# A change to a kernel

A Trainium2 kernel in raw Bass for eight cores. Each change is traced through the code before it is run; then its result is given, and at the end why.

## The inputs

From the reference program:

~~~python
D_MODEL = 1024
BATCH = 8
SEQ = 2048
DEPTH = 1
CTX_LEN = 256
GRID_W = 64
CHUNK = 64
EPS = 1e-6
RET_HEADS = 4
RET_DK = 256
RET_DV = 512
RET_QK = RET_HEADS * RET_DK
RET_V = RET_HEADS * RET_DV
ROPE_THETA = 10000.0
ROPE_FREQS = RET_DK // 4
SSD_INNER = 2 * D_MODEL
SSD_HEADDIM = 64
SSD_HEADS = SSD_INNER // SSD_HEADDIM
SSD_GROUPS = 8
SSD_HPG = SSD_HEADS // SSD_GROUPS
SSD_STATE = 128
SSD_BC = SSD_GROUPS * SSD_STATE
SSD_CONV_W = 5
SSD_CONV_DIM = SSD_INNER + 2 * SSD_BC
SSD_NORM_GROUP = SSD_INNER // SSD_GROUPS
N_BRANCH = 2
IN_SIZES = (RET_QK, RET_QK, RET_V, RET_V, SSD_INNER, SSD_CONV_DIM, 2 * SSD_HEADS, N_BRANCH * D_MODEL)
IN_OFFSETS = tuple(int(o) for o in np.cumsum(IN_SIZES)[:-1])
IN_DIM = int(sum(IN_SIZES))
def setup_inputs(seed: int = 0) -> dict:
    key = jax.random.key(seed)
    ks = jax.random.split(key, 20)
    nrm = lambda k, shape, scale: jax.random.normal(k, shape, jnp.float32) * scale
    x = nrm(ks[0], (BATCH, SEQ, D_MODEL), 1.0)
    c = nrm(ks[1], (BATCH, D_MODEL), 1.0)
    ctx = nrm(ks[2], (BATCH, CTX_LEN, D_MODEL), 1.0)
    c_ctx = nrm(ks[3], (D_MODEL,), 1.0)
    w_mod = nrm(ks[4], (DEPTH, D_MODEL, 3 * D_MODEL), 0.5 * D_MODEL ** -0.5)
    b_mod = nrm(ks[5], (DEPTH, 3 * D_MODEL), 0.02)
    norm_pre_w = 1.0 + nrm(ks[6], (DEPTH, D_MODEL), 0.02)
    norm_post_w = 1.0 + nrm(ks[7], (DEPTH, D_MODEL), 0.02)
    w_in = nrm(ks[8], (DEPTH, D_MODEL, IN_DIM), D_MODEL ** -0.5)
    gamma0 = 1.0 - 2.0 ** (-5.0 - np.arange(RET_HEADS))
    ret_decay = (jnp.asarray(np.log(gamma0 / (1.0 - gamma0)), jnp.float32)[None, None, :]
                 + nrm(ks[9], (DEPTH, 2, RET_HEADS), 0.1))
    ret_gn_w = 1.0 + nrm(ks[10], (DEPTH, RET_V), 0.02)
    ssd_conv_w = nrm(ks[11], (DEPTH, SSD_CONV_W, SSD_CONV_DIM), SSD_CONV_W ** -0.5)
    ssd_conv_b = nrm(ks[12], (DEPTH, SSD_CONV_DIM), 0.02)
    dt0 = jnp.exp(jax.random.uniform(ks[13], (DEPTH, 2, SSD_HEADS), jnp.float32,
                                     float(np.log(1e-3)), float(np.log(1e-1))))
    ssd_dt_bias = dt0 + jnp.log(-jnp.expm1(-dt0))
    ssd_a_log = jnp.log(jax.random.uniform(ks[14], (DEPTH, 2, SSD_HEADS), jnp.float32, 1.0, 16.0))
    ssd_D = 1.0 + nrm(ks[15], (DEPTH, SSD_HEADS), 0.1)
    ssd_norm_w = 1.0 + nrm(ks[16], (DEPTH, SSD_INNER), 0.02)
    w_ret_o = nrm(ks[17], (DEPTH, RET_V, D_MODEL), RET_V ** -0.5)
    w_ssd_o = nrm(ks[18], (DEPTH, SSD_INNER, D_MODEL), SSD_INNER ** -0.5)
    w_out = nrm(ks[19], (DEPTH, D_MODEL, D_MODEL), D_MODEL ** -0.5)
    return {'x': x, 'c': c, 'ctx': ctx, 'c_ctx': c_ctx, 'w_mod': w_mod, 'b_mod': b_mod,
            'norm_pre_w': norm_pre_w, 'norm_post_w': norm_post_w, 'w_in': w_in,
            'ret_decay': ret_decay, 'ret_gn_w': ret_gn_w, 'ssd_conv_w': ssd_conv_w,
            'ssd_conv_b': ssd_conv_b, 'ssd_dt_bias': ssd_dt_bias, 'ssd_a_log': ssd_a_log,
            'ssd_D': ssd_D, 'ssd_norm_w': ssd_norm_w, 'w_ret_o': w_ret_o, 'w_ssd_o': w_ssd_o,
            'w_out': w_out}
~~~

## The kernel

This version passes the check below. Parts that the changes do not touch are left out, as marked.

~~~python
import numpy as np
import ml_dtypes
from contextlib import ExitStack
import concourse.bass as bass
import concourse.mybir as mybir
from concourse.bass_utils import run_bass_kernel_spmd
F32 = mybir.dt.float32
BF16 = mybir.dt.bfloat16
AF = mybir.ActivationFunctionType
ALU = mybir.AluOpType
EPS = 1e-6
NTOK = 2304
NCTX = 256
NLAT = 2048
V_NPW, V_BMOD, V_CONVW, V_CONVB, V_GNW, V_SNW, NV = 0, 8, 32, 192, 224, 240, 256
R_NPOST, R_BG, R_D, R_DTB, R_ALOG, R_RDEC, NR = 0, 1024, 2048, 2080, 2144, 2208, 2216
RS = 2048
C_TRI, C_L, C_ONES, NC_SSD = 0, 256, 512, 640
class Counts:
    def __init__(self, nc, stack, table):
# ... lines 21 to 27 stand in the diff
        name = self.AGAIN.get(name, name)
        if name not in self.sems:
            self.sems[name] = self.stack.enter_context(self.nc.semaphore("s_" + name))
            self.n[name] = 0
        return self.sems[name], name
    def step(self, name, *key):
        s, b = self.base(name)
        self.n[b] += 1
        self.seen[(name,) + key] = (name, self.n[b])
        return s, 1
    def dma(self, name, *key):
        s, b = self.base(name)
        self.n[b] += 16
        self.seen[(name,) + key] = (name, self.n[b])
        return s, 16
    def at(self, name, *key):
        return self.sem(name), self.table.get((name,) + key, (name, 1))[1]
    def slot(self, name, slot, *key):
        s, b = self.base(name + str(slot))
        self.n[b] += 16
        self.seen[(name,) + key] = (name + str(slot), self.n[b])
        return s, 16
    def landed(self, name, *key):
        got = self.table.get((name,) + key, (name + "0", 1))
        return self.sem(got[0]), got[1]
def emit_program(table):
    nc = bass.Bass("TRN2", target_bir_lowering=False)
    def din(name, shape, dt=F32):
        return nc.dram_tensor(name, list(shape), dt, kind="ExternalInput").ap()
    x_d = din("x", [NLAT, 1024])
    ctx_d = din("ctx", [NCTX, 1024])
    cct_d = din("cct", [128, 16])
    w_mod_d = din("w_mod", [1024, 3072])
    w_in_d = din("w_in", [1024, 14400])
    w_ret_o_d = din("w_ret_o", [2048, 1024])
    w_ssd_o_d = din("w_ssd_o", [2048, 1024])
    w_out_d = din("w_out", [1024, 1024])
    vecs_d = din("vecs", [128, NV])
    rows_d = din("rows", [1, NR])
    identb_d = din("identb", [128, 128], BF16)
    ropet_d = din("ropet", [128, 2 * NLAT])
    dlt_d = din("dlt", [128, 512])
    io_d = din("io", [128, 512])
    erc_d = din("erc", [47, 4096], BF16)
    ko_d = din("ko", [128, 4])
    ssdc_d = din("ssdc", [128, NC_SSD])
    negm_d = din("negm", [128, 1024], BF16)
    identf_d = din("identf", [128, 128])
    out_d = nc.dram_tensor("out", [NLAT, 1024], F32, kind="ExternalOutput").ap()
    gt_d = nc.dram_tensor("gt_scr", [1, 1024], F32, kind="Internal").ap()
    EC_d = nc.dram_tensor("ec_scr", [8, 16, 2, 4, 128], F32, kind="Internal").ap()
    XA_d = nc.dram_tensor("xa_scr", [3, 64, NLAT], BF16, kind="Internal").ap()
    YA_d = nc.dram_tensor("ya_scr", [3, 64, NLAT], BF16, kind="Internal").ap()
    yrT_d = nc.dram_tensor("yrT_scr", [2048, NLAT], BF16, kind="Internal").ap()
    ysT_d = nc.dram_tensor("ysT_scr", [2048, NLAT], BF16, kind="Internal").ap()
    w_in_v = w_in_d.rearrange("(kc p) n -> p kc n", p=128)
    w_mod_v = w_mod_d.rearrange("(kc p) n -> p kc n", p=128)
    pe, dve, act, pool, sp = nc.tensor, nc.vector, nc.scalar, nc.gpsimd, nc.sync
    engines = (("pe", pe), ("dve", dve), ("act", act), ("pool", pool), ("sp", sp))
    with ExitStack() as st:
        ct = Counts(nc, st, table)
        uid = [0]
        def sb(name, shape, dt, stack=st):
            uid[0] += 1
            return stack.enter_context(nc.sbuf_tensor("s%d_%s" % (uid[0], name), list(shape), dt))
        ps_all = st.enter_context(nc.psum_tensor("ps_all", [128, 4096], F32))
        def bank(i, n=1):
            return ps_all[:, i * 512:(i + n) * 512]
        def join(label):
            for name, e in engines:
                if name != "sp":
# ... lines 99 to 111 left out
        shf = sb("shf", [128, 8, 2], F32)
# ... lines 113 to 116 left out
        def stage_h(ph):
            wst = [sb("wst0_%d" % i, [128, 8, 256], F32, ph) for i in range(2)]
            rowsb = sb("rowsb", [128, 2048], F32, ph)
            Gt = sb("Gt0", [128, 1024], F32, ph)
            cct = sb("cct", [128, 8, 2], F32, ph)
            scc = sb("scc", [128, 8, 2], F32, ph)
            sccrep = sb("sccrep", [128, 8, 128], F32, ph)
            modv = sb("modv", [128, 24, 2], F32, ph)
# ... lines 125 to 132 left out
            def on_sp():
# ... lines 134 to 138 left out
                for u in range(12):
                    if u >= 2:
                        sp.wait_ge(*ct.at("modmm", u - 2))
                    sp.dma_start(out=wst[u % 2][:], in_=w_mod_v[:, :, u * 256:(u + 1) * 256]).then_inc(*ct.slot("wmod", u % 2, u))
                for t in range(18):
                    src = ctx_d[t * 128:(t + 1) * 128, :] if t < 2 else x_d[(t - 2) * 128:(t - 1) * 128, :]
                    if t >= 3:
                        sp.wait_ge(*ct.at("xb", t - 3))
                    sp.dma_start(out=xt[t % 3][:], in_=src).then_inc(*ct.slot("xin", t % 3, t))
                sp.wait_ge(*ct.at("gt", 1))
                sp.dma_start(out=gt_d[:, :], in_=Gt[0:1, :]).then_inc(*ct.dma("gtst", 0))
                for j in range(2):
                    sp.dma_start(out=ropet[:, j, :], in_=ropet_d[:, j * NLAT:(j + 1) * NLAT]).then_inc(*ct.dma("ropet", j))
            def on_pe():
                pe.wait_ge(*ct.at("sccrep", 0))
                for u in range(12):
                    pe.wait_ge(*ct.landed("wmod", u))
# ... lines 156 to 160 left out
                    if u >= 8:
                        for kc in range(8):
                            ins = pe.matmul(ps_gate[:, (u - 8) * 256:(u - 7) * 256], lhsT=sccrep[:, kc, :], rhs=wst[u % 2][:, kc, :],
# ... lines 164 to 172 left out
            def on_act():
# ... lines 174 to 179 left out
                for t in range(18):
                    act.wait_ge(*ct.landed("xin", t))
# ... lines 182 to 186 left out
            def on_dve():
                dve.wait_ge(*ct.at("scc", 0))
                dve.tensor_copy(out=sccrep[:], in_=scc[:, :, 0:1].broadcast_to([128, 8, 128])).then_inc(*ct.step("sccrep", 0))
                dve.wait_ge(*ct.at("nlg", 1))
                dve.tensor_scalar(out=lg[:], in0=nlg[:], scalar1=-1.0, scalar2=None, op0=ALU.mult)
                dve.wait_ge(*ct.at("aexp", 0))
                dve.tensor_scalar(out=Aneg[:], in0=Aneg[:], scalar1=-1.0, scalar2=None, op0=ALU.mult)
                dve.wait_ge(*ct.at("modmm", 11))
                dve.tensor_tensor(out=modv[:], in0=ps_mod.rearrange("p (a b) -> p a b", b=2),
                                  in1=vecs[:, V_BMOD:V_BMOD + 24].unsqueeze(2).broadcast_to([128, 24, 2]), op=ALU.add).then_inc(*ct.step("modv", 0))
                dve.tensor_tensor(out=Gt[:], in0=ps_gate, in1=rowsb[:, 1024:2048], op=ALU.add).then_inc(*ct.step("gt", 0))
                dve.wait_ge(*ct.at("modv", 0))
                dve.scalar_tensor_tensor(out=sc1[:], in0=modv[:, 8:16, :], scalar=1.0,
                                         in1=vecs[:, V_NPW:V_NPW + 8].unsqueeze(2).broadcast_to([128, 8, 2]),
                                         op0=ALU.add, op1=ALU.mult)
                dve.tensor_copy(out=shf[:], in_=modv[:, 0:8, :]).then_inc(*ct.step("shf", 0))
                dve.wait_ge(*ct.at("gt", 0))
                dve.tensor_tensor(out=Gt[:], in0=Gt[:], in1=rowsb[:, 0:1024], op=ALU.mult).then_inc(*ct.step("gt", 1))
                dve.wait_ge(*ct.at("shf", 0))
                for t in range(18):
# ... lines 207 to 212 left out
                    dve.tensor_scalar(out=xb[t % 2][:], in0=xt[t % 3][:], scalar1=rs[:, t:t + 1], scalar2=None, op0=ALU.mult).then_inc(*ct.step("xb", t))
                    dve.wait_ge(*ct.at("xtr", t))
                    for kc in range(8):
                        ins = dve.tensor_scalar(out=hT[:, kc, t * 128:(t + 1) * 128], in0=pst[t % 2][:, kc * 128:(kc + 1) * 128],
                                                scalar1=sc1[:, kc, which:which + 1], scalar2=shf[:, kc, which:which + 1], op0=ALU.mult, op1=ALU.add)
                    ins.then_inc(*ct.step("hT", t))
            def on_pool():
                pool.wait_ge(*ct.at("xb", 8))
                for u in range(4):
                    c0 = (1024, 0, 2048, 4096)[u]
                    pool.dma_start(out=wR[u][:], in_=w_in_v[:, :, c0:c0 + (256 if u < 2 else 512)]).then_inc(*ct.slot("wr", u, 0, u))
# ... lines 224 to 228 left out
        def stage_r(ph):
# ... lines 230 to 278 left out
            def on_sp():
# ... lines 280 to 282 left out
                for h in range(4):
                    for c in range(8):
# ... lines 285 to 287 left out
                        sp.dma_start(out=dst, in_=yT[n % 2][:]).then_inc(*ct.slot("yst", n % 2, n))
                sp.wait_ge(*ct.landed("yst", 30))
                sp.wait_ge(*ct.landed("yst", 31))
            def on_pe():
# ... lines 292 to 296 left out
                def k_context(h):
                    ps = begin(("kc", h))
                    pe.wait_ge(*ct.landed("wr", h, 0))
# ... lines 300 to 304 left out
                def kq(kind, h, b):
                    if kind == "q":
                        pe.wait_ge(*ct.landed("wr", h, 1))
# ... lines 308 to 316 left out
                def vg(kind, h, t):
# ... lines 318 to 320 left out
                    if t == 0:
                        pe.wait_ge(*ct.landed("wr", h, 2 if kind == "v" else 3))
# ... lines 323 to 411 left out
                for h in range(4):
                    k_transposes(h, 0)
                    for s in range(9):
                        if s < 8:
                            if s == 0:
                                pe.wait_ge(*ct.landed("wr", h, 1))
# ... lines 418 to 537 left out
            def on_dve():
                def mask(h):
                    dve.wait_ge(*ct.at("t1", h))
                    dve.scalar_tensor_tensor(out=Th[h % 2][:], in0=dlt[:], scalar=nlg[:, h:h + 1], in1=Th[h % 2][:],
                                             op0=ALU.mult, op1=ALU.max).then_inc(*ct.step("mx", h))
                def rope(kind, h, b, t):
# ... lines 544 to 548 left out
                    for j in range(2):
                        tab = ropet[:, j, tok(b)]
                        if kind == "k":
                            ins = dve.tensor_tensor(out=rt[n % 2][:, 2 * t + j, :], in0=ubank(u), in1=tab, op=ALU.mult)
                        else:
                            ins = dve.scalar_tensor_tensor(out=rt[n % 2][:, 2 * t + j, :], in0=ubank(u), scalar=1.0 / 16.0, in1=tab, op0=ALU.mult, op1=ALU.mult)
                        ins.then_inc(*ct.step("rm", kind, h, b, 2 * t + j))
                def back_update(h, s):
# ... lines 557 to 562 left out
                    else:
                        dve.wait_ge(*ct.at("Sb", h, s - 1))
                        dve.scalar_tensor_tensor(out=S32[:], in0=S32[:], scalar=g256[:, 4 + h:5 + h], in1=bank(b0, 2), op0=ALU.mult, op1=ALU.add).then_inc(*ct.step("sbu", h, s))
                def fwd_update(h, c):
# ... lines 567 to 570 left out
                    else:
                        dve.wait_ge(*ct.at("Sf", h, c))
                        dve.scalar_tensor_tensor(out=S32[:], in0=S32[:], scalar=g256[:, h:h + 1], in1=bank(2, 2), op0=ALU.mult, op1=ALU.add).then_inc(*ct.step("sfu", h, c))
                def masked(h, c):
# ... lines 575 to 581 left out
                    dve.tensor_tensor(out=Mr[c % 2][:].rearrange("p a b -> p (a b)"), in0=bank(4), in1=Th[h % 2][:], op=ALU.mult).then_inc(*ct.step("M", h, c))
                def scaled_q(h, c):
# ... lines 584 to 591 left out
                    dve.tensor_tensor(out=Qs[c % 2][:], in0=QT[:, :, c * 256:(c + 1) * 256].unsqueeze(1).broadcast_to([128, 2, 2, 256]),
                                      in1=rfb[h % 2][:].unsqueeze(2).broadcast_to([128, 2, 2, 256]), op=ALU.mult).then_inc(*ct.step("Qs", h, c))
                def y_out(h, c, it):
                    n = h * 8 + c
                    dve.wait_ge(*ct.at("ytr", h, c, it))
                    if it == 0 and n >= 2:
                        dve.wait_ge(*ct.landed("yst", n - 2))
# ... lines 599 to 607 left out
                for h in range(4):
# ... lines 609 to 615 left out
                    for c in range(8):
# ... lines 617 to 631 left out
                        dve.scalar_tensor_tensor(out=nmr[c % 2][:], in0=mv[c % 2][:, :, 0], scalar=-1.0, in1=rstd[c % 2][:],
                                                 op0=ALU.mult, op1=ALU.mult).then_inc(*ct.step("nmr", h, c))
# ... lines 634 to 641 left out
            def on_pool():
                def weights(h, u):
# ... lines 644 to 646 left out
                    pool.dma_start(out=wR[u][:], in_=w_in_v[:, :, c0:c0 + (256 if u < 2 else 512)]).then_inc(*ct.slot("wr", u, h, u))
                def rope_sums(kind, h, b):
# ... lines 649 to 653 left out
                    pool.tensor_tensor(out=dst[:, 1, t0:t0 + 512], in0=rt[n % 2][:, 1, :], in1=rt[n % 2][:, 2, :], op=ALU.add).then_inc(*ct.step("rsum", kind, h, b, 1))
# ... lines 655 to 660 left out
                for h in range(4):
# ... lines 662 to 665 left out
                    for c in range(8):
# ... lines 667 to 669 left out
                        pool.tensor_scalar(out=rstd[c % 2][:], in0=mv[c % 2][:, :, 1], scalar1=EPS, scalar2=None, op0=ALU.add).then_inc(*ct.step("veps", h, c))
                        pool.wait_ge(*ct.at("veps", h, c))
                        pool.tensor_tensor(out=rstd[c % 2][:], in0=rstd[c % 2][:], in1=mhalf[:], op=ALU.pow).then_inc(*ct.step("rstd", h, c))
                        for it in range(2):
# ... lines 674 to 679 left out
                            pool.tensor_tensor(out=yg[it][:], in0=yn[it][:], in1=Gs[(2 * c + it) % 4][:], op=ALU.mult).then_inc(*ct.step("yg", h, c, it))
# ... lines 681 to 698 left out
        def stage_p(ph):
# ... lines 700 to 737 left out
            def on_pe():
                pe.wait_ge(*ct.landed("wdt", 0))
# ... lines 740 to 765 left out
            def on_act():
# ... lines 767 to 786 left out
                for s in (1, 2):
                    act.wait_ge(*ct.at("res", "A", s))
                    act.activation(out=spA[s][:], in_=rA[:], func=AF.Copy).then_inc(*ct.step("spl", "A", s))
                    act.wait_ge(*ct.at("res", "Y", s))
                    act.activation(out=spY[s][:], in_=rY[:], func=AF.Copy).then_inc(*ct.step("spl", "Y", s))
            def on_dve():
                for b, (t0, t1) in enumerate(((0, 8), (8, 16), (16, 18))):
                    dve.wait_ge(*ct.at("dtmm", t1 - 1))
                    dve.tensor_tensor(out=xd[:, t0:t1, :], in0=bank(b)[:, 0:(t1 - t0) * 64].rearrange("p (a b) -> p a b", b=64),
                                      in1=rowss[:, R_DTB - RS:R_DTB - RS + 64].unsqueeze(1).broadcast_to([128, t1 - t0, 64]), op=ALU.add).then_inc(*ct.step("xdt", b))
                dve.wait_ge(*ct.at("xdt", 2))
                dve.scalar_tensor_tensor(out=ee[:].rearrange(flat), in0=xd[:].rearrange(flat), scalar=-1.0, in1=xd[:].rearrange(flat),
                                         op0=ALU.mult, op1=ALU.min).then_inc(*ct.step("nab", 0))
                dve.wait_ge(*ct.at("sp2", 0))
                dve.scalar_tensor_tensor(out=dt[:].rearrange(flat), in0=xd[:].rearrange(flat), scalar=0.0, in1=ee[:].rearrange(flat),
                                         op0=ALU.max, op1=ALU.add).then_inc(*ct.step("dts", 0))
                dve.wait_ge(*ct.at("dts", 0))
                dve.tensor_tensor(out=aa[:], in0=dt[:], in1=Aneg[:].unsqueeze(1).broadcast_to([128, 18, 64]), op=ALU.mult).then_inc(*ct.step("aa", 0))
                dve.tensor_scalar(out=lnd[:].rearrange(flat), in0=dt[:].rearrange(flat), scalar1=1e-37, scalar2=None, op0=ALU.max).then_inc(*ct.step("lnd", 0))
                for d in range(2):
                    dve.wait_ge(*ct.at("wrx", d, 1))
                    dve.tensor_tensor(out=wall[:, d, :, :], in0=wr[:, d, :, :], in1=dt[:, :, d * 32:(d + 1) * 32], op=ALU.mult)
# ... lines 809 to 817 left out
                for s in (1, 2):
                    dve.wait_ge(*ct.at("spl", "A", s - 1))
                    if s == 2:
                        dve.wait_ge(*ct.at("res", "A", 1))
                    dve.tensor_tensor(out=rA[:], in0=(AT if s == 1 else rA)[:], in1=spA[s - 1][:], op=ALU.subtract).then_inc(*ct.step("res", "A", s))
                    dve.wait_ge(*ct.at("spl", "Y", s - 1))
                    if s == 2:
                        dve.wait_ge(*ct.at("res", "Y", 1))
                    dve.tensor_tensor(out=rY[:], in0=(YT if s == 1 else rY)[:], in1=spY[s - 1][:], op=ALU.subtract).then_inc(*ct.step("res", "Y", s))
            def on_pool():
                pool.dma_start(out=wdt[:], in_=w_in_v[:, :, 12288:12352]).then_inc(*ct.slot("wdt", 0, 0))
# ... lines 829 to 835 left out
        def stage_s(ph):
# ... lines 837 to 902 left out
            def on_sp():
                def quad(m):
# ... lines 905 to 907 left out
                    for d in range(2):
                        r0 = d * 32 + g * 4
                        sp.dma_start(out=ER[32 * d:32 * d + 3, m % 2, :, :], in_=XA_d[:, r0:r0 + 4, q * 512:(q + 1) * 512]).then_inc(*ct.slot("erow", m % 2, m, "x", d))
                        for s in range(3):
                            sp.dma_start(out=EL[32 * d + 3 + 4 * s:32 * d + 7 + 4 * s, m % 2, :], in_=YA_d[s, r0:r0 + 4, q * 512:(q + 1) * 512]).then_inc(*ct.slot("erow", m % 2, m, s, d))
                def ec_load(n):
                    if n >= 2:
                        sp.wait_ge(*ct.at("Cs", (n - 2) // 16, (n - 2) % 16))
                    sp.dma_start(out=ecb[n % 2][:].rearrange("p d r i -> p (d r i)"),
                                 in_=EC_d[n // 16, n % 16, :, :, :].rearrange("(o d) r i -> o (d r i)", o=1).partition_broadcast(128)).then_inc(*ct.slot("ecl", n % 2, n))
                def y_store(g, p):
                    n = g * 8 + p
                    sp.wait_ge(*ct.at("fin", g, p))
                    sp.dma_start(out=ysT_d[g * 256:(g + 1) * 256, p * 256:(p + 1) * 256].rearrange("(fc p) t -> p fc t", p=128), in_=ysT[n % 2][:]).then_inc(*ct.slot("ysd", n % 2, n))
# ... lines 922 to 941 left out
                for n in (62, 63):
                    sp.wait_ge(*ct.landed("ysd", n))
            def on_pe():
# ... lines 945 to 949 left out
                def project(u):
# ... lines 951 to 953 left out
                    if b == 0:
                        pe.wait_ge(*ct.landed("ws", g, k))
# ... lines 956 to 958 left out
                def z_unit(u):
                    ps = begin(u)
                    g, blk, fc = u[1:]
                    if blk == 0 and fc == 0:
                        pe.wait_ge(*ct.landed("ws", g, 4))
# ... lines 964 to 966 left out
                def exponents(g, c):
                    m = g * 4 + c // 4
                    for d in range(2):
# ... lines 970 to 973 left out
                        if c % 4 == 0 and d == 0:
                            pe.wait_ge(*ct.landed("erow", m, 2, 1))
# ... lines 976 to 1180 left out
            def on_dve():
                def tap(g, k, kk):
                    wk = vecs[:, V_CONVW + kk * 32 + chan(g, k):V_CONVW + kk * 32 + chan(g, k) + 1]
                    u = 0 if k < 3 else 260
                    if kk == 0:
# ... lines 1186 to 1190 left out
                        dve.tensor_scalar(out=acc[:, u:2308], in0=raw[k % 2][:, u:2308], scalar1=wk, scalar2=None, op0=ALU.mult).then_inc(*ct.step("tap", g, k, 0))
                    else:
                        dve.wait_ge(*ct.at("tap", g, k, kk - 1))
                        dve.scalar_tensor_tensor(out=acc[:, u:2308], in0=raw[k % 2][:, u + kk:2308 + kk], scalar=wk, in1=acc[:, u:2308],
                                                 op0=ALU.mult, op1=ALU.add).then_inc(*ct.step("tap", g, k, kk))
                def masked(g, c):
# ... lines 1197 to 1202 left out
                    dve.tensor_tensor(out=Ms[c % 2][:].rearrange("p d r i -> p (d r) i"), in0=bank(4 + c % 2)[:, 0:128].unsqueeze(1).broadcast_to([128, 8, 128]),
                                      in1=Dec[c % 2][:].rearrange("p d (r i) -> p (d r) i", r=4), op=ALU.mult).then_inc(*ct.step("Ms", g, c))
                def gated(g, p):
# ... lines 1206 to 1213 left out
                    dve.tensor_tensor(out=e2[p % 2][:], in0=bank(2 + p % 2).rearrange("p (q t) -> p q t", q=2), in1=szT[:, :, p * 256:(p + 1) * 256], op=ALU.mult).then_inc(*ct.step("zm", g, p))
                def finish(g, p):
                    n = g * 8 + p
                    dve.wait_ge(*ct.at("rb", g, p))
                    if n >= 2:
                        dve.wait_ge(*ct.landed("ysd", n - 2))
                    dve.tensor_tensor(out=ysT[n % 2][:], in0=e2[p % 2][:], in1=rb[p % 2][:].unsqueeze(1).broadcast_to([128, 2, 256]), op=ALU.mult).then_inc(*ct.step("fin", g, p))
                def chain(g, s):
# ... lines 1222 to 1230 left out
                    dve.tensor_tensor(out=T32[:].rearrange("p d (r q) -> p d r q", q=64), in0=S32[(s - 1) % 2][:].rearrange("p d (r q) -> p d r q", q=64),
                                      in1=ET[:, s, :, g * 4:(g + 1) * 4].unsqueeze(3).broadcast_to([128, 2, 4, 64]), op=ALU.mult).then_inc(*ct.step("smul", g, s))
                    dve.wait_ge(*ct.at("smul", g, s))
                    dve.wait_ge(*ct.at("smm", g, s))
                    dve.tensor_tensor(out=S32[s % 2][:].rearrange("p d q -> p (d q)"), in0=T32[:].rearrange("p d q -> p (d q)"), in1=bank(s % 2), op=ALU.add).then_inc(*ct.step("sadd", g, s))
# ... lines 1236 to 1256 left out
            def on_pool():
                def weights(g, k):
# ... lines 1259 to 1262 left out
                    c0 = 8192 + chan(g, k) * 128 if k < 4 else 6144 + g * 256
                    pool.dma_start(out=(wx[k] if k < 4 else wz)[:], in_=w_in_v[:, :, c0:c0 + (128 if k < 4 else 256)]).then_inc(*ct.slot("ws", k, g, k))
                def scaled_c(g, c):
                    n = g * 16 + c
                    pool.wait_ge(*ct.landed("ecl", n))
                    if c >= 2:
                        pool.wait_ge(*ct.at("ymm", g, c - 2))
                    elif g > 0:
                        pool.wait_ge(*ct.at("ymm", g - 1, 14 + c))
                    if c == 0:
                        pool.wait_ge(*ct.at("conv", g, 3))
                    u0 = ytok(2 + c)
                    pool.tensor_tensor(out=Cs[c % 2][:].rearrange("p d r i -> p (d r) i"), in0=CT[:, u0:u0 + 128].unsqueeze(1).broadcast_to([128, 8, 128]),
                                       in1=ecb[n % 2][:].rearrange("p d r i -> p (d r) i"), op=ALU.mult).then_inc(*ct.step("Cs", g, c))
                def skip_weights(g):
                    if g > 0:
                        pool.wait_ge(*ct.at("ymm", g - 1, 15))
                        pool.wait_ge(*ct.at("Scopy", g - 1, 16))
                    else:
                        pool.wait_ge(*ct.at("sconst", 2))
                    dDt = S32[1][:].rearrange("p d (r i) -> p (d r) i", i=128)
                    pool.tensor_tensor(out=dDt, in0=identf[:].unsqueeze(1).broadcast_to([128, 4, 128]),
                                       in1=rowss[:, R_D - RS + g * 4:R_D - RS + g * 4 + 4].unsqueeze(2).broadcast_to([128, 4, 128]), op=ALU.mult).then_inc(*ct.step("dDx", g, 0))
                    pool.wait_ge(*ct.at("dDx", g, 0))
                    pool.tensor_copy(out=dD[:, 0, :, :], in_=dDt).then_inc(*ct.step("dDx", g, 1))
                    pool.wait_ge(*ct.at("dDx", g, 1))
                    pool.tensor_tensor(out=dD[:, 1, :, :], in0=dDt, in1=dD[:, 0, :, :], op=ALU.subtract).then_inc(*ct.step("dD", g))
                def weighted_x(g, s):
                    if s >= 4:
                        pool.wait_ge(*ct.at("smm", g, s - 4))
                    f, b = s, bwd_tiles[s]
                    for t in (f, b):
                        pool.wait_ge(*ct.at("xbev", g, max(i for i, pr in enumerate(pairs) if t in pr)))
                    for d, t in ((0, f), (1, b)):
                        ins = pool.tensor_tensor(out=xw[s % 4][:, d, :].rearrange("p (r q) -> p r q", q=64), in0=XB[:, t, 0:256].rearrange("p (r q) -> p r q", q=64),
                                                 in1=wall[:, d, t, g * 4:(g + 1) * 4].unsqueeze(2).broadcast_to([128, 4, 64]), op=ALU.mult)
                    ins.then_inc(*ct.step("xw", g, s))
                for k in (0, 1, 4, 2, 3):
                    weights(0, k)
                pool.memset(EL[:], 1.0).then_inc(*ct.step("el1", 0))
                pool.memset(onesb[:], 1.0)
                pool.memset(epsc[:], EPS).then_inc(*ct.step("epsc", 0))
                for rv in raw:
                    for (p0, p1) in ((0, 2), (258, 262), (2310, 2312)):
                        ins = pool.memset(rv[:, p0:p1], 0.0)
                ins.then_inc(*ct.step("pad", 0))
                for G in range(-1, 8):
                    for c in range(16):
                        if G >= 0 and c < 15:
                            scaled_c(G, c + 1)
                        if c % 4 == 1:
                            weights(G + 2, c // 4)
                        if c == 2 and G >= 0:
                            weights(G + 1, 4)
                    if G == 7:
                        break
                    skip_weights(G + 1)
                    for s in range(17):
                        weighted_x(G + 1, s)
                    scaled_c(G + 1, 0)
            on_sp()
            on_pe()
            on_act()
            on_dve()
            on_pool()
        def stage_o(ph):
            mT = sb("mT", [128, 8, NLAT], BF16, ph)
            yB = sb("yB", [128, 4, 16, 512], BF16, ph)
            wo = [sb("wo%d" % i, [128, 16, 256], BF16, ph) for i in range(2)]
            wg = [sb("wg%d" % i, [128, 8, 256], BF16, ph) for i in range(2)]
            wf = sb("wf", [128, 8, 1024], BF16, ph)
# ... lines 1334 to 1341 stand in the diff
            def unit(n, tb, f):
                return n * 8 + tb * 2 + f
            def on_sp():
                def y_load(br, tb):
                    if br == 1:
                        sp.wait_ge(*ct.at("oo", unit(3, tb, 1)))
                    sp.dma_start(out=yB[:, tb, :, :], in_=(yrT_d if br == 0 else ysT_d)[:, tb * 512:(tb + 1) * 512].rearrange("(kc p) t -> p kc t", p=128)).then_inc(*ct.slot("yb", tb, br, tb))
                def w_stage(n, q):
                    i = n * 8 + q
                    if i >= 2:
                        sp.wait_ge(*ct.at("wcast", i - 2))
                    src = (w_ret_o_d if n < 4 else w_ssd_o_d).rearrange("(kc p) n -> p kc n", p=128)[:, q * 2:q * 2 + 2, (n % 4) * 256:(n % 4 + 1) * 256]
                    sp.dma_start(out=wst[i % 2][:], in_=src).then_inc(*ct.slot("wst", i % 2, i))
                y_load(0, 0)
                for q in range(8):
                    w_stage(0, q)
                for tb in range(1, 4):
                    y_load(0, tb)
                sp.wait_ge(*ct.at("gtst", 0))
                sp.dma_start(out=Gt[:], in_=gt_d[0:1, :].partition_broadcast(128)).then_inc(*ct.dma("gtl", 0))
                for n in range(1, 5):
                    for q in range(8):
                        w_stage(n, q)
                for tb in range(4):
                    y_load(1, tb)
                for n in range(5, 8):
# ... lines 1368 to 1382 stand in the diff
                    for tb in range(4):
                        for f in range(2):
                            u = unit(n, tb, f)
                            if u >= 2:
                                pe.wait_ge(*ct.at("om", u - 2))
                            if tb == 0 and f == 0:
                                pe.wait_ge(*ct.landed("wgl", n))
                            for kc in range(8):
                                ins = pe.matmul(bank(2 + u % 2), lhsT=wg[n % 2][:, kc, f * 128:(f + 1) * 128], rhs=hT[:, kc, 256 + tb * 512:256 + (tb + 1) * 512],
                                                start=(kc == 0), stop=(kc == 7))
                            ins.then_inc(*ct.step("og", u))
                            if tb == 0 and f == 0:
                                pe.wait_ge(*ct.at("wcast", n * 8 + 7))
                            if n % 4 == 0 and f == 0:
                                pe.wait_ge(*ct.landed("yb", n // 4, tb))
                            for kc in range(16):
                                ins = pe.matmul(bank(u % 2), lhsT=wo[n % 2][:, kc, f * 128:(f + 1) * 128], rhs=yB[:, tb, kc, :], start=(kc == 0), stop=(kc == 15))
                            ins.then_inc(*ct.step("oo", u))
                pe.wait_ge(*ct.landed("wfl", 0))
                for t in range(16):
                    po = bank(4 + 2 * (t % 2), 2)
                    if t % 4 == 0:
                        pe.wait_ge(*ct.at("madd", unit(7, t // 4, 1)))
                    if t >= 2:
                        pe.wait_ge(*ct.at("scl", t - 2))
                    for half in range(2):
                        for kc in range(8):
                            ins = pe.matmul(po[:, half * 512:(half + 1) * 512], lhsT=mT[:, kc, t * 128:(t + 1) * 128], rhs=wf[:, kc, half * 512:(half + 1) * 512],
                                            start=(kc == 0), stop=(kc == 7))
                    ins.then_inc(*ct.step("of_mm", t))
            def on_act():
                def weights(n, q):
                    i = n * 8 + q
                    act.wait_ge(*ct.landed("wst", i))
                    if q == 0 and n >= 2:
                        act.wait_ge(*ct.at("oo", unit(n - 2, 3, 1)))
                    fac = V_GNW if n < 4 else V_SNW
                    for j in range(2):
                        kc = q * 2 + j
                        ins = act.activation(out=wo[n % 2][:, kc, :], in_=wst[i % 2][:, j, :], func=AF.Identity,
                                             scale=vecs[:, fac + kc:fac + kc + 1])
                    ins.then_inc(*ct.step("wcast", i))
                for q in range(8):
                    weights(0, q)
                for n in range(8):
                    for tb in range(4):
                        for f in range(2):
                            u = unit(n, tb, f)
                            act.wait_ge(*ct.at("og", u))
                            if u >= 2:
                                act.wait_ge(*ct.at("om", u - 2))
                            act.activation(out=sg[u % 2][:], in_=bank(2 + u % 2), func=AF.Sigmoid).then_inc(*ct.step("sg", u))
                        if n < 7 and tb < 2:
                            for q in range(4 * tb, 4 * tb + 4):
                                weights(n + 1, q)
                for t in range(16):
                    po = bank(4 + 2 * (t % 2), 2)
                    act.wait_ge(*ct.at("of_mm", t))
                    if t > 0:
                        act.wait_ge(*ct.at("frc", t - 1))
                    for half in range(2):
                        if t + half > 0:
                            act.wait_ge(*ct.at("fsq", t - (half == 0), 1 - half))
                        act.activation(out=junk[:], in_=po[:, half * 512:(half + 1) * 512], func=AF.Square, accum_out=ssf[:, half:half + 1]).then_inc(*ct.step("fsq", t, half))
                    act.wait_ge(*ct.at("fsum", t))
                    act.activation(out=ssf[:, 3:4], in_=ssf[:, 2:3], func=AF.Sqrt, scale=1.0 / 1024.0, bias=EPS).then_inc(*ct.step("frt", t))
            def on_dve():
                for n in range(8):
                    for tb in range(4):
                        for f in range(2):
                            u = unit(n, tb, f)
                            dve.wait_ge(*ct.at("oo", u))
                            dve.wait_ge(*ct.at("sg", u))
                            if n < 4:
                                dve.tensor_tensor(out=mT[:, n * 2 + f, tb * 512:(tb + 1) * 512], in0=bank(u % 2), in1=sg[u % 2][:], op=ALU.mult).then_inc(*ct.step("om", u))
                            else:
                                if u >= 34:
                                    dve.wait_ge(*ct.at("madd", u - 2))
                                dve.tensor_tensor(out=tm[u % 2][:], in0=bank(u % 2), in1=sg[u % 2][:], op=ALU.mult).then_inc(*ct.step("om", u))
                dve.wait_ge(*ct.at("gtl", 0))
                for t in range(16):
                    po = bank(4 + 2 * (t % 2), 2)
                    dve.wait_ge(*ct.at("fsq", t, 1))
                    if t > 0:
                        dve.wait_ge(*ct.at("frt", t - 1))
                    dve.tensor_tensor(out=ssf[:, 2:3], in0=ssf[:, 0:1], in1=ssf[:, 1:2], op=ALU.add).then_inc(*ct.step("fsum", t))
                    dve.wait_ge(*ct.at("frt", t))
                    if t > 0:
# ... lines 1471 to 1479 stand in the diff
                        pool.wait_ge(*ct.at("og", unit(n - 2, 3, 1)))
                    c0 = 12352 + n * 256
                    pool.dma_start(out=wg[n % 2][:], in_=w_in_v[:, :, c0:c0 + 256]).then_inc(*ct.slot("wgl", n % 2, n))
                for n in range(2):
                    gate_weights(n)
                for n in range(8):
                    if n >= 4:
                        for tb in range(4):
                            for f in range(2):
                                u = unit(n, tb, f)
                                mdst = mT[:, (n - 4) * 2 + f, tb * 512:(tb + 1) * 512]
                                pool.wait_ge(*ct.at("om", u))
                                pool.tensor_tensor(out=mdst, in0=mdst, in1=tm[u % 2][:], op=ALU.add).then_inc(*ct.step("madd", u))
                    if n + 2 < 8:
                        gate_weights(n + 2)
                    if n == 1:
                        pool.dma_start(out=wf[:], in_=w_out_d.rearrange("(kc p) n -> p kc n", p=128)).then_inc(*ct.slot("wfl", 0, 0))
# ... lines 1497 to 1503 stand in the diff
            on_dve()
            on_pool()
        for label, stage in enumerate((stage_h, stage_r, stage_p, stage_s, stage_o)):
            with ExitStack() as ph:
                stage(ph)
            if stage is stage_r:
                early.close()
                mid = ExitStack()
                ET = sb("ET", [128, 17, 2, 32], F32, mid)
                wall = sb("wall", [128, 2, 18, 32], F32, mid)
            if stage is stage_s:
                mid.close()
            join(label)
        return nc, ct.seen
def build_program():
    table = emit_program({})[1]
    return emit_program(table)[0]
def host_constants():
    bf = ml_dtypes.bfloat16
    identb = np.eye(128, dtype=np.float32).astype(bf)
    inv_freq = (10000.0 ** (-np.arange(64, dtype=np.float32) / 64.0)).astype(np.float32)
    tok = np.arange(NLAT)
    ang = np.concatenate([(tok // 64).astype(np.float32)[None, :] * inv_freq[:, None], (tok % 64).astype(np.float32)[None, :] * inv_freq[:, None]], axis=0).astype(np.float32)
    ropet = np.concatenate([np.cos(ang), np.sin(ang)], axis=1).astype(np.float32)
    j = np.arange(128, dtype=np.float32)[:, None]
    i2 = np.arange(256, dtype=np.float32)[None, :]
    dlt = np.concatenate([i2 - j, i2 - j - 128.0], axis=1).astype(np.float32)
    io = np.repeat(np.concatenate([i2 + 1.0, 256.0 - i2], axis=1), 128, axis=0).astype(np.float32)
    ko = np.concatenate([255.0 - j, 127.0 - j, j, j + 128.0], axis=1).astype(np.float32)
    k = np.arange(128)[:, None]
    i = np.arange(128)[None, :]
    tri = np.stack([(k <= i), (k >= i)], axis=1).astype(np.float32).reshape(128, 256)
    L = np.stack([(k > i), (k < i)], axis=1).astype(np.float32).reshape(128, 256)
    ones = np.ones((128, 128), np.float32)
    ssdc = np.concatenate([tri, L, ones], axis=1).astype(np.float32)
    NEG = -30000.0
    negm = np.stack([np.where(i >= k, 0.0, NEG), np.where(i < k, 0.0, NEG)], axis=1)
    negm = np.repeat(negm[:, :, None, :], 4, axis=2).reshape(128, 1024).astype(np.float32).astype(bf)
    erc = np.zeros((47, 2, 4, 512), np.float32)
    for d in range(2):
        for s in range(3):
            for r in range(4):
                erc[32 * d + 3 + 4 * s + r, :, r, :] = 1.0
    erc = erc.reshape(47, 4096).astype(bf)
    return dict(identb=identb, erc=erc, ropet=ropet, dlt=dlt, io=io, ko=ko, ssdc=ssdc, negm=negm,
                identf=np.eye(128, dtype=np.float32))
def host_inputs(inputs):
    f = np.float32
    col = lambda v: np.ascontiguousarray(np.asarray(v, f).reshape(-1, 128).T)
    conv_w = np.asarray(inputs["ssd_conv_w"][0], f)
    vecs = np.concatenate([
        col(inputs["norm_pre_w"][0]), col(inputs["b_mod"][0]),
        np.concatenate([col(conv_w[kk]) for kk in range(5)], axis=1),
        col(inputs["ssd_conv_b"][0]), col(inputs["ret_gn_w"][0]), col(inputs["ssd_norm_w"][0])], axis=1).astype(f)
    assert vecs.shape == (128, NV)
    rows = np.concatenate([
        np.asarray(inputs["norm_post_w"][0], f), np.asarray(inputs["b_mod"][0], f)[2048:3072],
        np.asarray(inputs["ssd_D"][0], f), np.asarray(inputs["ssd_dt_bias"][0], f).reshape(-1),
        np.asarray(inputs["ssd_a_log"][0], f).reshape(-1), np.asarray(inputs["ret_decay"][0], f).reshape(-1)])[None, :].astype(f)
    assert rows.shape == (1, NR)
    perm = np.concatenate([np.arange(64), np.arange(128, 192), np.arange(64, 128), np.arange(192, 256)])
    qk = (np.arange(8)[:, None] * 256 + perm[None, :]).reshape(-1)
    w_in = np.array(inputs["w_in"][0], f)
    w_in[:, :2048] = w_in[:, qk]
    shared = dict(
        w_mod=np.ascontiguousarray(inputs["w_mod"][0], f), w_in=w_in,
        w_ret_o=np.ascontiguousarray(inputs["w_ret_o"][0], f), w_ssd_o=np.ascontiguousarray(inputs["w_ssd_o"][0], f),
        w_out=np.ascontiguousarray(inputs["w_out"][0], f), vecs=vecs, rows=rows)
    shared.update(host_constants())
    maps = []
    for b in range(8):
        cc = np.stack([np.asarray(inputs["c"][b], f), np.asarray(inputs["c_ctx"], f)], axis=1)
# ... lines 1576 to 1580 left out
def kernel(**inputs):
    maps = host_inputs(inputs)
    nc = build_program()
    res = run_bass_kernel_spmd(nc, maps, core_ids=list(range(8)))
    return np.stack([np.asarray(r["out"], np.float32) for r in res.results], axis=0)
~~~

## The check

Each version is built for the chip and then run in the instruction-level simulator with its race detector on. The run must end, and the outputs must be finite and agree with the reference within bounds. A version can fail by a data race, a semaphore race, a deadlock, NaN or inf, wrong values, a read of memory that it has not written, or a refusal by the build. The simulator fills memory that was never written with NaN and refuses most reads of bytes that still belong to an earlier tile.

## Change 1, to the kernel above

~~~diff
--- before.py
+++ after.py
@@ -21,7 +21,8 @@
         self.nc, self.stack, self.table = nc, stack, table
         self.sems, self.n, self.seen = {}, {}, {}
     AGAIN = {"oo": "xtr", "om": "hT", "og": "modmm", "sg": "xsq", "wcast": "xrt", "madd": "xb", "fsq": "xrc", "fsum": "scc", "frt": "nlg", "frc": "aexp",
-             "scl": "modv", "res": "shf", "of_mm": "sccrep", "xf0": "xin0", "xf1": "xin1", "of0": "wmod0", "of1": "wmod1", "wst0": "xin2"}
+             "scl": "modv", "res": "shf", "of_mm": "sccrep", "xf0": "xin0", "xf1": "xin1", "of0": "wmod0", "of1": "wmod1", "wst0": "xin2",
+             "xf2": "erow0", "xf3": "erow1", "of2": "ecl0", "of3": "ecl1"}
     def sem(self, name):
         return self.base(name)[0]
     def base(self, name):
@@ -1334,8 +1335,8 @@
             wst = [sb("wst%d" % i, [128, 2, 256], F32, ph) for i in range(2)]
             sg = [sb("sg%d" % i, [128, 512], F32, ph) for i in range(2)]
             tm = [sb("tm%d" % i, [128, 512], F32, ph) for i in range(2)]
-            xF = [sb("xF%d" % i, [128, 1024], F32, ph) for i in range(2)]
-            oF = [sb("oF%d" % i, [128, 1024], F32, ph) for i in range(2)]
+            xF = [yB[:, tb, :, :].rearrange("p a b -> p (a b)").bitcast(F32)[:, i * 1024:(i + 1) * 1024] for tb in range(4) for i in range(4)]
+            oF = [sb("oF%d" % i, [128, 1024], F32, ph) for i in range(4)]
             junk = sb("junkF", [128, 512], BF16, ph)
             Gt = sb("Gt", [128, 1024], F32, ph)
             ssf = sb("ssf", [128, 4], F32, ph)
@@ -1368,15 +1369,13 @@
                     for q in range(8):
                         w_stage(n, q)
                 for t in range(16):
-                    if t >= 2:
-                        sp.wait_ge(*ct.at("res", t - 2))
-                    sp.dma_start(out=xF[t % 2][:], in_=x_d[t * 128:(t + 1) * 128, :]).then_inc(*ct.slot("xf", t % 2, t))
-                    if t >= 1:
-                        sp.wait_ge(*ct.at("res", t - 1))
-                        sp.dma_start(out=out_d[(t - 1) * 128:t * 128, :], in_=oF[(t - 1) % 2][:]).then_inc(*ct.slot("of", (t - 1) % 2, t - 1))
-                sp.wait_ge(*ct.at("res", 15))
-                sp.dma_start(out=out_d[1920:2048, :], in_=oF[1][:]).then_inc(*ct.slot("of", 1, 15))
-                for t in (14, 15):
+                    if t % 4 == 0:
+                        sp.wait_ge(*ct.at("oo", unit(7, t // 4, 1)))
+                    sp.dma_start(out=xF[t], in_=x_d[t * 128:(t + 1) * 128, :]).then_inc(*ct.slot("xf", t % 4, t))
+                for t in range(16):
+                    sp.wait_ge(*ct.at("res", t))
+                    sp.dma_start(out=out_d[t * 128:(t + 1) * 128, :], in_=oF[t % 4][:]).then_inc(*ct.slot("of", t % 4, t))
+                for t in range(12, 16):
                     sp.wait_ge(*ct.landed("of", t))
             def on_pe():
                 for n in range(8):
@@ -1471,9 +1470,9 @@
                         dve.wait_ge(*ct.at("scl", t - 1))
                     dve.reciprocal(out=ssf[:, 3:4], in_=ssf[:, 3:4]).then_inc(*ct.step("frc", t))
                     dve.wait_ge(*ct.at("frc", t))
-                    if t >= 2:
-                        dve.wait_ge(*ct.landed("of", t - 2))
-                    dve.scalar_tensor_tensor(out=oF[t % 2][:], in0=po, scalar=ssf[:, 3:4], in1=Gt[:], op0=ALU.mult, op1=ALU.mult).then_inc(*ct.step("scl", t))
+                    if t >= 4:
+                        dve.wait_ge(*ct.landed("of", t - 4))
+                    dve.scalar_tensor_tensor(out=oF[t % 4][:], in0=po, scalar=ssf[:, 3:4], in1=Gt[:], op0=ALU.mult, op1=ALU.mult).then_inc(*ct.step("scl", t))
             def on_pool():
                 def gate_weights(n):
                     if n >= 2:
@@ -1497,7 +1496,7 @@
                 for t in range(16):
                     pool.wait_ge(*ct.landed("xf", t))
                     pool.wait_ge(*ct.at("scl", t))
-                    pool.tensor_tensor(out=oF[t % 2][:], in0=oF[t % 2][:], in1=xF[t % 2][:], op=ALU.add).then_inc(*ct.step("res", t))
+                    pool.tensor_tensor(out=oF[t % 4][:], in0=oF[t % 4][:], in1=xF[t], op=ALU.add).then_inc(*ct.step("res", t))
             on_sp()
             on_pe()
             on_act()
~~~

### Trace

1. The hunks in order.
 - `AGAIN` gains `xf2`→`erow0`, `xf3`→`erow1`, `of2`→`ecl0`, `of3`→`ecl1`.
 - `xF` becomes 16 float32 views of `yB`; `oF` grows from 2 to 4 buffers.
 - `on_sp`: the x loads run in a loop of their own, gated every fourth trip by `oo`; the stores follow in a second loop; the tail waits for stores 12 to 15.
 - `on_dve`: the reuse wait becomes `landed("of", t - 4)`, and the slot becomes `oF[t % 4]`.
 - `on_pool`: the residual add uses `oF[t % 4]` and `xF[t]`.

2. Semaphore names. `ct.slot("xf", 2, t)` calls `base("xf2")`, which maps to `erow0`. The count `self.n["erow0"]` carries on from stage S, and `seen` keeps `("xf2", value)`. `landed("xf", t)` then resolves `xf2` to the same semaphore. Stage S's `quad` and `ec_load` use `erow` and `ecl`, stage O uses neither under its old name, and `join(label)` lies between the stages. There is no mix-up of names; the carried base is included in the table values.

3. The views. `yB[:, tb, :, :]` is 16 × 512 bf16 = 8192 elements, or 16384 bytes, per partition. As float32 it is 4096 elements, and i = 0..3 takes 0:1024 up to 3072:4096. The outer comprehension loop is `tb` and the inner is `i`, so `xF[t]` is tb = t // 4, i = t % 4. `xF[0]` is tb 0 bytes 0:4096; `xF[6]` is tb 1 bytes 8192:12288; `xF[15]` is tb 3 bytes 12288:16384. All are contiguous and in bounds, with 4-byte aligned starts relative to `yB`. Two dropped `xF` tiles free 8192 bytes and two new `oF` tiles take 8192, so space does not change. The Pool add has float32 operands in SBUF only, which is legal.

4. Can a load overwrite `yB` while PE still reads it? The last reads of tb are the matmuls of `unit(7, tb, 0)` and `unit(7, tb, 1)`. For t = 0 SP waits for `oo` of unit 57, for t = 4 unit 59, for t = 8 unit 61, for t = 12 unit 63. `oo` is attached to the kc = 15 matmul, and the Trainium skill's TensorE page states that matmuls complete in program order. So both halves have been read. The earlier write `y_load(1, tb)` was waited for by PE at n = 4, f = 0, ahead of those reads. The bytes are free when each load starts.

5. Can the `oF` ring race? DVE writes `oF[0]` at t = 0, Pool adds after `scl` 0, and SP stores after `res` 0 on `of0`. At t = 4 DVE first takes `landed("of", 0)`, then writes `oF[0]`. Store 4 needs `res` 4, which needs `scl` 4, which follows that wait. So stores 0 and 4 never share `of0` in flight. The same chain holds for 7 after 3 and 15 after 11. The tail waits for 12, 13, 14 and 15 cover the last store on all four semaphores.

6. Deadlock? SP issues all loads after units 57, 59, 61, 63 only. Those PE units need `om`, the weights and the gates, and all `w_stage` calls are issued earlier on SP. DVE's first wait for a store is at t = 4 for store 0; SP reaches store 0 once unit 63 is done and `res` 0 arrives. Pool reaches `res` 0 from load 0 and `scl` 0. No cycle appears.

7. The removed waits. The old load loop held `sp.wait_ge(*ct.at("res", t - 2))` before load t. `res` t − 2 follows Pool's `landed("xf", t - 2)`, so the semaphore of slot t % 2 had only one load in flight, and its wait had been taken before the next increment began. This wait went with the hunk. What takes its place for the semaphore, not for the buffer?

8. Walk the `xf0` semaphore, which is `xin0`, with B its count on entering the x loads. Load 0 takes it to B + 16, load 4 to B + 32, load 8 to B + 48 and load 12 to B + 64. Pool waits for B + 16 before the residual of t = 0. Before load 4, SP waits only for `oo` of unit 59. Does unit 59 imply that load 0 has landed? PE's path to it goes through `om`, `og`, `wcast` and the `yb` loads of n = 4; none waits for `xf`. ACT and DVE in those units wait for `og`, `oo`, `sg`, `madd`, not for `xf`. Pool's `madd` work comes ahead of its first `xf` wait. So nothing orders the landing of load 0 before the issue of load 4.

9. Does SP's own queue close this? Both loads are on one queue. The Trainium skill's DMA page says that completion is not FIFO per issuing engine, that each of up to 16 engines posts its own +1, and that two DMAs in flight on one semaphore can meet an earlier wait with the later one's engine completions. With [128, 1024] loads spread over 16 engines, eight increments from load 0 and eight from load 4 make B + 16. Pool's wait then passes with part of `xF[0]` unlanded. The buffers are distinct, but the semaphore is shared.

10. How wide is it? At t = 12 SP waits for unit 63, while Pool's first residual needs `scl` 0, which needs `of_mm` 0, after unit 63 on PE. Loads 4 and 8 are issued before Pool can even take its wait for load 0, whatever the timing. The same holds on `xf1`, `erow0` and `erow1`: loads 5, 6 and 7 against waits for 1, 2 and 3. A middle trip, load 8 against the wait for load 4, has the same shape. Only the final target, B + 64, needs every increment on its semaphore.

11. Weighing. The aliasing over `yB` is closed by `oo`, and the `oF` ring is closed by `landed("of", t - 4)`. The load semaphores are not closed: Pool's wait for B + 16 can be met by increments of load 0 and load 4 alike, on every schedule that the code allows. Early reading of `xF[0]` would be its consequence, so the semaphore fault ranks first. Values would probably look right in a simple run, since the loads are issued far ahead, but a detector that checks ordering of increments against waits should report it. The forecast is a semaphore race, with some doubt left over whether loads of one queue are treated as ordered.

Verdict before the run: it fails with a semaphore race (chance of passing: 15 in 100).

### Result

The version failed with a semaphore race.

~~~text
SemaphoreRace: Pool (I-24529) waits for semaphore $104 s_xin0 >= 112, which can be met by SP (I-21623) (incremented it to 112) and also by SP (I-21638) (incremented it to 160): on hardware the wait may pass after either.
~~~

## Trying a fix

Steps 8 to 10 found this fault. `s_xin0` holds 96 after stage H; load 0 takes it to 112 (I-21623) and load 12 to 160 (I-21638). A repair must let no Pool wait share its semaphore with a later, uncounted load; one semaphore per `yB` quarter, awaited whole, does so.

~~~diff
--- before.py
+++ after.py
@@ -1372,5 +1372,5 @@
                     if t % 4 == 0:
                         sp.wait_ge(*ct.at("oo", unit(7, t // 4, 1)))
-                    sp.dma_start(out=xF[t], in_=x_d[t * 128:(t + 1) * 128, :]).then_inc(*ct.slot("xf", t % 4, t))
+                    sp.dma_start(out=xF[t], in_=x_d[t * 128:(t + 1) * 128, :]).then_inc(*ct.slot("xf", t // 4, t))
                 for t in range(16):
                     sp.wait_ge(*ct.at("res", t))
@@ -1495,5 +1495,5 @@
                         pool.dma_start(out=wf[:], in_=w_out_d.rearrange("(kc p) n -> p kc n", p=128)).then_inc(*ct.slot("wfl", 0, 0))
                 for t in range(16):
-                    pool.wait_ge(*ct.landed("xf", t))
+                    pool.wait_ge(*ct.landed("xf", t // 4 * 4 + 3))
                     pool.wait_ge(*ct.at("scl", t))
                     pool.tensor_tensor(out=oF[t % 4][:], in0=oF[t % 4][:], in1=xF[t], op=ALU.add).then_inc(*ct.step("res", t))
~~~

Loads 0 to 3 now raise `xf0` from 96 to 160, and Pool waits for 160, which needs every increment; the other three groups follow the same pattern on their own semaphores. All loads precede the stores on SP and need only `oo`, so no cycle arises. Space and names stay as they were. The `oF` ring is closed by its waits. The remaining doubt is a fault in the float32 views or the carried `erow` and `ecl` counts. Chance of passing: 90 in 100.

The patched version passed the check.

The run confirms that the race is gone and that no other fault shows in the simulator; the patched version was not run on a chip. The patch cures the fault and keeps the early loads. It gives up the single-load wait: the residual of t = 0 now waits for loads 1 to 3 too. The cause's "must let no Pool wait share its semaphore with a later, uncounted load" is too strong: such a load is safe when its increments are ordered after the wait, or after the increments that the wait counts.

## Why change 1 failed

The Trainium skill's DMA page decides it: engines post their increments separately, completion is not FIFO per issuer, and two DMAs in flight on one semaphore can meet an earlier target together. Before the change, `sp.wait_ge(*ct.at("res", t - 2))` put each load after Pool's wait for the previous one on its semaphore. A chip could let Pool read a partly landed `xF[0]` (not run).

The trace in hindsight. The forecast was right, by the reported cause. Steps 7 to 9 decided it.

Step 10 is false in "before Pool can even take its wait for load 0, whatever the timing". Pool takes `landed("xf", t)` before `scl`, after the last `madd`, and nothing there waits for SP to issue loads 4 or 8. Step 11 repeats it as "on every schedule". The order is open, which is enough for the race.

Step 2 leans on the left-out body of `join`. The patched version keeps the aliasing over `yB`, the `oF` ring and the renamed semaphores, and the simulator reported no fault in them.

To carry over. When a change issues several DMAs ahead and drops a wait tied to their consumer, check for each semaphore whether an intermediate target is waited for while a later DMA on it may be in flight whose increments are ordered neither after the wait nor after the increments that the wait counts; separate buffers do not help, while waiting for the total of all DMAs issued on it does.
